# A change to a kernel

A Trainium2 kernel in Tile. Each change is traced through the code before it is run; then its result is given, and at the end why.

## The inputs

From the reference program:

~~~python
D_MODEL = 1024
BATCH = 1
SEQ = 512
DEPTH = 1
D_MIX = D_MODEL
D_HYENA = D_MIX // 2
D_ATTN = D_MIX - D_HYENA
HEAD_DIM = 64
N_HEADS = D_ATTN // HEAD_DIM
HYENA_ORDER = 2
SHORT_CONV = 3
FILTER_EMB = 33
FILTER_BANDS = (FILTER_EMB - 1) // 2
FILTER_WIDTH = 64
N_DIRS = 2
DECAY_TARGET = 1e-2
FAST_DECAY_PCT = 0.3
SLOW_DECAY_PCT = 1.5
DILATED_PATTERNS = ((128, 1), (512, 4), (2048, 16))
D_FF = 2816
RMS_EPS = 1e-6
NEG_INF = -1e30
kernel_name = "hybrid_hyena_dilated_attn_macaron_block"
_drawn_inputs = setup_inputs
def setup_inputs(seed: int = 0) -> dict:
    key = jax.random.key(seed)
    ks = jax.random.split(key, 32)
    f32 = jnp.float32
    nrm = lambda k, shape, s: jax.random.normal(k, shape, f32) * s
    gain = lambda k, n: 1.0 + 0.02 * jax.random.normal(k, (n,), f32)
    D, F = D_MODEL, D_FF
    return {
        "x": jax.random.normal(ks[0], (BATCH, SEQ, D), f32),
        "ffn1_norm_g": gain(ks[1], D),
        "ffn1_w_gate": nrm(ks[2], (D, F), D ** -0.5),
        "ffn1_w_up": nrm(ks[3], (D, F), D ** -0.5),
        "ffn1_w_down": nrm(ks[4], (F, D), F ** -0.5),
        "mix_norm_g": gain(ks[5], D),
        "w_in": nrm(ks[6], (D, 3 * D_HYENA + 3 * D_ATTN), D ** -0.5),
        "hy_conv_w": nrm(ks[7], (SHORT_CONV, 3 * D_HYENA), SHORT_CONV ** -0.5),
        "hy_conv_b": nrm(ks[8], (3 * D_HYENA,), 0.02),
        "hy_filt_w1": nrm(ks[9], (FILTER_EMB, FILTER_WIDTH), FILTER_EMB ** -0.5),
        "hy_filt_b1": nrm(ks[10], (FILTER_WIDTH,), 0.1),
        "hy_filt_w2": nrm(ks[11], (FILTER_WIDTH, FILTER_WIDTH), FILTER_WIDTH ** -0.5),
        "hy_filt_b2": nrm(ks[12], (FILTER_WIDTH,), 0.1),
        "hy_filt_w3": nrm(ks[13], (FILTER_WIDTH, FILTER_WIDTH), FILTER_WIDTH ** -0.5),
        "hy_filt_b3": nrm(ks[14], (FILTER_WIDTH,), 0.1),
        "hy_filt_w_out": nrm(ks[15], (FILTER_WIDTH, HYENA_ORDER * N_DIRS * D_HYENA), 0.1 * FILTER_WIDTH ** -0.5),
        "hy_filt_freq": 1.0 + 0.1 * jax.random.normal(ks[16], (FILTER_WIDTH,), f32),
        "hy_filt_skip": nrm(ks[17], (HYENA_ORDER, D_HYENA), 0.5),
        "hy_out_norm_g": gain(ks[18], D_HYENA),
        "attn_out_norm_g": gain(ks[19], D_ATTN),
        "w_out": nrm(ks[20], (D_MIX, D), D_MIX ** -0.5),
        "ffn2_norm_g": gain(ks[21], D),
        "ffn2_w_gate": nrm(ks[22], (D, F), D ** -0.5),
        "ffn2_w_up": nrm(ks[23], (D, F), D ** -0.5),
        "ffn2_w_down": nrm(ks[24], (F, D), F ** -0.5),
        "final_norm_g": gain(ks[25], D),
    }
def setup_inputs(seed=0):
    import zlib
    import numpy as np
    out = dict(_drawn_inputs(seed))
    spreads = {}
    factors = {'ffn1_norm_g': 4.625,
     'hy_out_norm_g': 6.678,
     'attn_out_norm_g': 5.939,
     'ffn2_norm_g': 8.0,
     'final_norm_g': 2.796}
    for name, (base, spread) in spreads.items():
        noise = np.random.default_rng([zlib.crc32(name.encode()), seed]).standard_normal(out[name].shape)
        drawn = base * np.exp(spread * noise) if base else spread * noise
        out[name] = __import__('jax').numpy.asarray(drawn.astype(out[name].dtype))
    for name, factor in factors.items():
        out[name] = (out[name] * factor).astype(out[name].dtype)
    return out
~~~

## The kernel

This version passes the check below.

~~~python
import math
from contextlib import ExitStack
import numpy as np
import concourse.bass as bass
import concourse.tile as tile
from concourse import mybir
from concourse.masks import make_identity
from concourse._compat import with_exitstack
F32 = mybir.dt.float32
F32R = mybir.dt.float32r
AF = mybir.ActivationFunctionType
ALU = mybir.AluOpType
PSUM = bass.MemoryType.PSUM
DRAM = bass.MemoryType.DRAM
P = 128
S = 512
D = 1024
DT = D // P
FF = 2816
FT = FF // P
HALF = FT // 2
C = 512
CT = C // P
HD = 64
NH = 8
EPS = 1e-6
BIG = 1e30
PAIRS = ((0, 2), (1, 3))
EMB = 33
FW = 64
CW = 256
NG1, NGM, NGH, NGA, NG2, NGF, NCW, NCB = 0, 8, 16, 20, 24, 32, 40, 76
NCOL = 88
WR, WB, HQ, SB, UC, ZB, X1B = 2, 3, 3, 3, 3, 3, 3
TWO_PI = 2.0 * math.pi
SLOW = 1.1
class Ctx:
    pass
class Event:
    t = None
class Merge:
    def __init__(self):
        self.clk = {"P": 0.0, "V": 0.0}
        self.live = []
        self.now = 0.0
        self.n = 0
    def spawn(self, gen, prio):
        self.n += 1
        s = [prio, self.n, gen, self.now, None]
        self.live.append(s)
        self._step(s)
    def fire(self, ev):
        ev.t = self.now
    def _step(self, s):
        s[4] = next(s[2], None)
        if s[4] is None:
            self.live.remove(s)
    def run(self):
        while self.live:
            best = None
            for s in list(self.live):
                req = s[4]
                while req is not None and req[0] == "W" and req[1].t is not None:
                    s[3] = self.now = max(s[3], req[1].t)
                    self._step(s)
                    req = s[4]
                if req is None or req[0] == "W":
                    continue
                key = (max(s[3], self.clk[req[0]]), s[0], s[1])
                if best is None or key < best[0]:
                    best = (key, s)
            if best is None:
                if not self.live:
                    break
                if any(s[4][0] != "W" or s[4][1].t is not None for s in self.live):
                    continue
                raise RuntimeError("streams wait for each other")
            (start, _, _), s = best
            req = s[4]
            cost = req[1] * (SLOW if req[0] == "V" else 1.0)
            self.clk[req[0]] = start + cost
            s[3] = self.now = start + cost + (req[2] if len(req) > 2 else 0.4)
            self._step(s)
def mm3(nc, ps, lhs, rhs, start, stop):
    (lh, ll), (rh, rl) = lhs, rhs
    nc.tensor.matmul(ps, lh, rh, start=start, stop=False)
    nc.tensor.matmul(ps, lh, rl, start=False, stop=False)
    nc.tensor.matmul(ps, ll, rh, start=False, stop=stop)
def wblk(w, i, n=P):
    return w[0][:, i * n:(i + 1) * n], w[1][:, i * n:(i + 1) * n]
class Weights:
    def __init__(self, g, srcs):
        self.g, self.srcs = g, srcs
        self.raw, self.hi, self.lo, self.i = {}, {}, {}, 0
    def load(self, i):
        if i < len(self.srcs) and i not in self.raw:
            self.raw[i] = self.g.wp.tile([P, 1024], F32, tag="wr", name="wr", bufs=WR)
            self.g.nc.sync.dma_start(self.raw[i], self.srcs[i])
    def high(self, i):
        if i < len(self.srcs) and i not in self.hi:
            self.load(i)
            self.hi[i] = self.g.wp.tile([P, 1024], F32R, tag="wh", name="wh", bufs=WB)
            self.g.nc.scalar.activation(self.hi[i], self.raw[i], AF.Copy)
    def low(self, i):
        if i < len(self.srcs) and i not in self.lo:
            self.high(i)
            self.lo[i] = self.g.wp.tile([P, 1024], F32R, tag="wl", name="wl", bufs=WB)
            self.g.nc.vector.tensor_tensor(out=self.lo[i], in0=self.raw[i],
                                           in1=self.hi[i].bitcast(F32), op=ALU.subtract)
    def take(self):
        i = self.i
        self.i += 1
        for j in range(i, i + WB - 1):
            self.low(j)
        self.high(i + WB - 1)
        return self.hi[i], self.lo[i]
    def tick(self):
        self.low(self.i + WB - 2)
        for j in range(self.i + WB - 1, self.i + WB - 1 + WR):
            self.load(j)
def gained(g, src, col):
    nc = g.nc
    hi = g.wp.tile([P, S], F32R, tag="xh", name="xh", bufs=DT)
    lo = g.wp.tile([P, S], F32R, tag="xl", name="xl", bufs=DT)
    sc = g.cols[:, col:col + 1]
    nc.scalar.activation(hi, src, AF.Copy, scale=sc)
    nc.vector.scalar_tensor_tensor(out=lo, in0=src, scalar=sc, in1=hi.bitcast(F32),
                                   op0=ALU.mult, op1=ALU.subtract)
    return hi, lo
class SumSq:
    def __init__(self, g):
        self.g, self.acc, self.last = g, None, None
    def add(self, src, last=False):
        g = self.g
        if self.acc is None:
            self.acc = g.wp.tile([P, S], F32, tag="ssq", name="ssq", bufs=2)
            g.nc.scalar.activation(self.acc, src, AF.Square)
            return
        sq = g.wp.tile([P, S], F32, tag="sq", name="sq", bufs=2)
        g.nc.scalar.activation(sq, src, AF.Square)
        if last:
            self.last = sq
        else:
            g.nc.gpsimd.tensor_tensor(out=self.acc, in0=self.acc, in1=sq, op=ALU.add)
    def rstd(self, n, lag, res, m=None, ev=None, keep=True):
        g, nc = self.g, self.g.nc
        yield "V", 0.0, lag
        yield "P", 1.7
        pc = psum(g, "pc")
        parts = [t for t in (self.acc, self.last) if t is not None]
        for b in range(4):
            for i, t in enumerate(parts):
                nc.tensor.matmul(pc[:, b:b + 1], t[:, b * P:(b + 1) * P], g.ones[:, 0:1],
                                 start=i == 0, stop=i == len(parts) - 1)
        yield "V", 0.7, 2.0
        std = g.wp.tile([P, 4], F32, tag="std", name="std", bufs=2)
        nc.scalar.activation(std, pc[:, 0:4], AF.Sqrt, bias=g.eps, scale=1.0 / n)
        rc = g.wp.tile([P, 4], F32, tag="rc", name="rc", bufs=2)
        nc.vector.reciprocal(rc, std)
        dg = g.wp.tile([P, S], F32, tag="sq", name="dg", bufs=2)
        for b in range(4):
            nc.vector.tensor_scalar_mul(dg[:, b * P:(b + 1) * P], g.ident, rc[:, b:b + 1])
        yield "P", 0.9
        pb = psum(g, "pb")
        nc.tensor.matmul(pb, g.ones, dg, start=True, stop=True)
        res["rc"], res["rb"] = rc, pb
        if keep:
            yield "V", 0.0, 0.9
            res["rb"] = g.wp.tile([P, S], F32, tag="rb", name="rb", bufs=2)
            nc.scalar.copy(res["rb"], pb)
        if ev is not None:
            m.fire(ev)
def psum(g, name):
    return g.ps.tile([P, S], F32, tag="ps", name=name)
def ffn(g, m, fp, xg, nrm, nev, done):
    nc = g.nc
    evs = {}
    def evac(ft, pg, pu, ev):
        yield "W", nev
        yield "V", 2.4, 1.0
        rb = nrm["rb"]
        z = fp.tile([P, S], F32, tag="z", name="z", bufs=2)
        u = fp.tile([P, S], F32, tag="u", name="u", bufs=2)
        nc.vector.tensor_tensor(out=z, in0=pg, in1=rb, op=ALU.mult)
        nc.scalar.activation(z, z, AF.Silu)
        nc.vector.tensor_tensor(out=u, in0=pu, in1=rb, op=ALU.mult)
        nc.vector.tensor_tensor(out=u, in0=u, in1=z, op=ALU.mult)
        hi = fp.tile([P, S], F32R, tag="gh", name="gh", bufs=HALF)
        lo = fp.tile([P, S], F32R, tag="gl", name="gl", bufs=HALF)
        nc.scalar.activation(hi, u, AF.Copy)
        nc.vector.tensor_tensor(out=lo, in0=u, in1=hi.bitcast(F32), op=ALU.subtract)
        gt[ft] = (hi, lo)
        m.fire(ev)
    def devac(d, ps, last):
        yield "V", 0.7
        nc.vector.scalar_tensor_tensor(out=g.x[d], in0=ps, scalar=0.5, in1=g.x[d],
                                       op0=ALU.mult, op1=ALU.add)
        if last:
            yield "V", 0.7, 1.0
            done(d)
    gt = {}
    for h in range(2):
        for f in range(HALF):
            pgu = []
            for _ in range(2):
                yield "V", 0.0, 0.0
                wc = g.w.take()
                ps = psum(g, "pgu")
                for k in range(DT):
                    if k == 3:
                        yield "V", 1.15, 0.0
                        g.w.tick()
                    if k % 2 == 0:
                        yield "P", 1.3, 0.0
                    mm3(nc, ps, wblk(wc, k), xg[k], k == 0, k == DT - 1)
                pgu.append(ps)
            ev = evs[h, f] = Event()
            m.spawn(evac(f, *pgu, ev), 0)
        wc, used = None, 8
        for d in range(DT):
            ps = psum(g, "pd")
            for k in range(HALF):
                if used == 8:
                    yield "V", 0.0, 0.0
                    wc, used = g.w.take(), 0
                if used == 3:
                    yield "V", 1.15, 0.0
                    g.w.tick()
                if d == 0:
                    yield "W", evs[h, k]
                yield "P", 0.65, 0.0
                mm3(nc, ps, wblk(wc, used), gt[k], k == 0, k == HALF - 1)
                used += 1
            m.spawn(devac(d, ps, h == 1), 0)
def split_tab(g, pool, name, src):
    nc = g.nc
    raw = g.wp.tile([P, 1024], F32, tag="wr", name="tabraw", bufs=WR)
    nc.sync.dma_start(raw, src)
    hi = pool.tile([P, 1024], F32R, tag=name + "h", name=name + "h", bufs=1)
    lo = pool.tile([P, 1024], F32R, tag=name + "l", name=name + "l", bufs=1)
    nc.scalar.activation(hi, raw, AF.Copy)
    nc.vector.tensor_tensor(out=lo, in0=raw, in1=hi.bitcast(F32), op=ALU.subtract)
    return hi, lo
def sin_layer(g, pool, out, ps, n, b, fr):
    nc = g.nc
    a = pool.tile([P, S], F32, tag="ff", name="fa", bufs=1)
    t = pool.tile([P, S], F32, tag="dec", name="ft", bufs=1)
    nc.vector.tensor_scalar(out=a[:n], in0=ps[:n], scalar1=b, scalar2=fr, op0=ALU.add, op1=ALU.mult)
    magic = 12582912.0
    nc.vector.tensor_scalar(out=t[:n], in0=a[:n], scalar1=1.0 / TWO_PI, scalar2=magic,
                            op0=ALU.mult, op1=ALU.add)
    nc.vector.tensor_scalar_add(t[:n], t[:n], -magic)
    c1 = 6.28125
    c2 = float(np.float32(np.round((TWO_PI - c1) * 2.0 ** 21) / 2.0 ** 21))
    c3 = float(np.float32(TWO_PI - c1 - c2))
    for c in (c1, c2, c3):
        nc.vector.scalar_tensor_tensor(out=a[:n], in0=t[:n], scalar=-c, in1=a[:n],
                                       op0=ALU.mult, op1=ALU.add)
    nc.vector.tensor_scalar(out=a[:n], in0=a[:n], scalar1=3.1415925, scalar2=-3.1415925,
                            op0=ALU.min, op1=ALU.max)
    nc.scalar.activation(out[:n], a[:n], AF.Sin)
def filters(g, pool, tpool, a):
    nc = g.nc
    yield "V", 2.3, 6.0
    g.ftab = split_tab(g, tpool, "ftab", a["ftab"])
    g.itab = split_tab(g, tpool, "itab", a["itab"])
    fq = pool.tile([P, 4], F32, tag="fq", name="fq", bufs=1)
    nc.sync.dma_start(fq, a["fcol"])
    zt = pool.tile([P, S], F32, tag="fr", name="zt", bufs=1)
    nc.sync.dma_start(zt[:EMB], a["zpos"])
    w1 = pool.tile([P, FW], F32, tag="w1", name="w1", bufs=1)
    nc.sync.dma_start(w1[:EMB], a["fw1"])
    w2 = pool.tile([P, 3 * FW], F32, tag="w2", name="w2", bufs=1)
    nc.sync.dma_start(w2[:FW], a["fw23"])
    yield "P", 0.9
    ps = psum(g, "pf")
    nc.tensor.matmul(ps[:FW], w1[:EMB], zt[:EMB], start=True, stop=True)
    yield "V", 4.0, 6.0
    h1 = pool.tile([P, S], F32, tag="fr", name="h1", bufs=1)
    sin_layer(g, pool, h1, ps, FW, fq[:FW, 1:2], fq[:FW, 0:1])
    yield "P", 0.9
    ps = psum(g, "pf")
    nc.tensor.matmul(ps[:FW], w2[:FW, 0:FW], h1[:FW], start=True, stop=True)
    yield "V", 4.0, 6.0
    h2 = pool.tile([P, S], F32, tag="fr", name="h2", bufs=1)
    sin_layer(g, pool, h2, ps, FW, fq[:FW, 2:3], fq[:FW, 0:1])
    yield "P", 0.9
    ps = psum(g, "pf")
    nc.tensor.matmul(ps, w2[:FW, FW:3 * FW], h2[:FW], start=True, stop=True)
    yield "V", 4.0, 6.0
    h3 = pool.tile([P, S], F32, tag="fr", name="h3", bufs=1)
    sin_layer(g, pool, h3, ps, P, fq[:, 3:4], fq[:, 0:1])
    yield "V", 1.0, 2.0
    nc.vector.memset(h3[FW:P, 0:1], 0.0)
    hs = [pool.tile([P, S], F32R, tag=f"hd{i}", name=f"hd{i}", bufs=1) for i in range(4)]
    nc.scalar.activation(hs[0], h3, AF.Copy)
    nc.vector.tensor_tensor(out=hs[1], in0=h3, in1=hs[0].bitcast(F32), op=ALU.subtract)
    for i in range(2):
        nc.scalar.copy(hs[2 + i][0:FW], hs[i][0:FW].bitcast(F32))
        nc.scalar.mul(hs[2 + i][FW:P], hs[i][FW:P].bitcast(F32), -1.0)
    for o in range(2):
        wr = pool.tile([P, C], F32, tag="fr", name="fwr", bufs=1)
        nc.sync.dma_start(wr, a["fwo"][o])
        yield "V", 0.0, 4.0
        wh = pool.tile([P, C], F32R, tag="fwh", name="fwh", bufs=1)
        wl = pool.tile([P, C], F32R, tag="fwl", name="fwl", bufs=1)
        yield "V", 0.6, 1.0
        nc.scalar.activation(wh, wr, AF.Copy)
        nc.vector.tensor_tensor(out=wl, in0=wr, in1=wh.bitcast(F32), op=ALU.subtract)
        sk = pool.tile([P, C], F32, tag="fr", name="sk", bufs=1)
        nc.sync.dma_start(sk[0:1], a["skip"][:, o * C:(o + 1) * C])
        acc = {}
        for r in range(4):
            dec = pool.tile([P, C], F32, tag="dec", name="dec", bufs=1)
            nc.sync.dma_start(dec, a["decay"][r])
            for i in range(2):
                yield "P", 0.65
                ps = psum(g, "pf")
                b = slice(r * P, (r + 1) * P)
                mm3(nc, ps, (hs[2 * i][:, b], hs[2 * i + 1][:, b]), (wh, wl), True, True)
                yield "V", 1.2, 1.2
                f = pool.tile([P, C], F32, tag="ff", name="ff", bufs=1)
                nc.vector.tensor_tensor(out=f, in0=ps, in1=dec, op=ALU.mult)
                if r == 0 and i == 0:
                    nc.vector.scalar_tensor_tensor(out=f[0:1], in0=sk[0:1], scalar=1.0 / 512.0,
                                                   in1=f[0:1], op0=ALU.mult, op1=ALU.add)
                fh = pool.tile([P, C], F32R, tag="fh", name="fh", bufs=1)
                fl = pool.tile([P, C], F32R, tag="fl", name="fl", bufs=1)
                nc.scalar.activation(fh, f, AF.Copy)
                nc.vector.tensor_tensor(out=fl, in0=f, in1=fh.bitcast(F32), op=ALU.subtract)
                for ii in ((i,) if r % 2 == 0 else (i, 1 - i)):
                    yield "P", 0.65
                    ps = psum(g, "pf")
                    t = slice((2 * r + ii) * P, (2 * r + ii + 1) * P)
                    mm3(nc, ps, (g.ftab[0][:, t], g.ftab[1][:, t]), (fh, fl), True, True)
                    yield "V", 0.6
                    hp = lambda n: pool.tile([P, C], F32, tag="H", name="H" + n, bufs=8)
                    if r in (0, 1):
                        acc[r, i, ii] = hp("a")
                        nc.scalar.copy(acc[r, i, ii], ps)
                        continue
                    d = acc[r - 2, i, ii]
                    if i == ii:
                        s = acc[i, ii, r - 2, "s"] = hp("s") if r == 2 else d
                        nc.vector.tensor_tensor(out=s, in0=d, in1=ps, op=ALU.add)
                    if i != ii or r == 2:
                        nc.vector.tensor_tensor(out=d, in0=d, in1=ps, op=ALU.subtract)
        hd = g.hdram[o]
        def put(row, slot, src):
            for h in range(2):
                nc.sync.dma_start(hd[row, h][:, slot * CW:(slot + 1) * CW], src[:, h * CW:(h + 1) * CW])
        for i, row, slot, op, u, v in (
                (0, 0, 0, ALU.add, (0, 0, 0, "s"), (0, 0, 1, "s")),
                (1, 1, 1, ALU.add, (1, 1, 0, "s"), (1, 1, 1, "s")),
                (0, 0, 1, ALU.subtract, (0, 0, 0, "s"), (0, 0, 1, "s")),
                (1, 2, 1, ALU.subtract, (1, 1, 0, "s"), (1, 1, 1, "s")),
                (0, 3, 0, ALU.add, (0, 0, 0), (1, 0, 1)),
                (1, 4, 1, ALU.add, (0, 1, 1), (1, 1, 0)),
                (0, 3, 1, ALU.subtract, (0, 0, 0), (1, 0, 1)),
                (1, 4, 0, ALU.subtract, (1, 1, 0), (0, 1, 1))):
            yield "V", 0.6, 2.0
            ho = pool.tile([P, C], F32, tag=("ff", "dec")[i], name="ho", bufs=1)
            nc.vector.tensor_tensor(out=ho, in0=acc[u], in1=acc[v], op=op)
            put(row, slot, ho)
            if row in (1, 2):
                hn = pool.tile([P, C], F32, tag="hn", name="hn", bufs=1)
                nc.scalar.mul(hn, ho, -1.0)
                put(row, 0, hn)
def conv_tile(g, pool, ps, ft, out):
    nc = g.nc
    u = pool.tile([P, S], F32, tag="ur", name="ur", bufs=3)
    nc.vector.tensor_tensor(out=u, in0=ps, in1=g.nm["rb"], op=ALU.mult)
    w = [g.cols[:, NCW + 12 * i + ft:NCW + 12 * i + ft + 1] for i in range(3)]
    nc.scalar.activation(out, u, AF.Identity, scale=w[1], bias=g.cols[:, NCB + ft:NCB + ft + 1])
    for i, (o0, o1, u0) in ((0, (128, 512, 0)), (0, (1, 128, 384)),
                            (2, (0, 384, 128)), (2, (384, 511, 1))):
        nc.vector.scalar_tensor_tensor(out=out[:, o0:o1], in0=u[:, u0:u0 + o1 - o0], scalar=w[i],
                                       in1=out[:, o0:o1], op0=ALU.mult, op1=ALU.add)
def split_to(g, hi, lo, src):
    g.nc.scalar.activation(hi, src, AF.Copy)
    g.nc.vector.tensor_tensor(out=lo, in0=src, in1=hi.bitcast(F32), op=ALU.subtract)
def to_time(g, srcs, pr):
    ps = psum(g, "ptr")
    for rr in range(2):
        for c in range(2):
            b = PAIRS[pr][rr]
            g.nc.tensor.transpose(ps[:, rr * CW + c * P: rr * CW + (c + 1) * P],
                                  srcs[c][:, b * P:(b + 1) * P], g.ident)
    return ps
def spectrum(g, pool, z, hsrc, half, m, free, freed):
    nc, v = g.nc, g.nc.vector
    tt = lambda o, a, b, op: v.tensor_tensor(out=o, in0=a, in1=b, op=op)
    ADD, SUB, MUL = ALU.add, ALU.subtract, ALU.mult
    xt = lambda n: pool.tile([P, 2 * CW], F32, tag="X", name="X" + n, bufs=8)
    lo_, hi_ = slice(0, CW), slice(CW, 2 * CW)
    def fwd(r):
        zz = z[r % 2]
        b = slice((r // 2) * CW, (r // 2 + 1) * CW)
        ps = psum(g, "pfw")
        for i in range(2):
            t = slice((2 * r + i) * P, (2 * r + i + 1) * P)
            mm3(nc, ps[:, i * CW:(i + 1) * CW], (g.ftab[0][:, t], g.ftab[1][:, t]),
                (zz[0][:, b], zz[1][:, b]), True, True)
        return ps
    yield "P", 1.3
    p0, p2 = fwd(0), fwd(2)
    yield "W", free
    yield "V", 1.2
    d, s = xt("d"), xt("s")
    nc.scalar.copy(d, p0)
    tt(s, d, p2, ADD)
    tt(d, d, p2, SUB)
    yield "P", 1.3
    p1, p3 = fwd(1), fwd(3)
    yield "V", 1.3
    t, e = xt("t"), xt("e")
    nc.scalar.copy(t, p1)
    tt(e, t, p3, SUB)
    tt(t, t, p3, ADD)
    def hload(row):
        h = pool.tile([P, 2 * CW], F32, tag="hq", name="hq", bufs=HQ)
        nc.sync.dma_start(h, hsrc[row, half])
        return h
    v3 = lambda x: x.rearrange("p (i c) -> p i c", i=2)
    swap = lambda x: v3(x)[:, ::-1, :]
    h02 = hload(0)
    y = {}
    for q, op in ((0, ADD), (2, SUB)):
        hi = hload(1 + q // 2)
        yield "V", 2.4
        x = xt("x")
        tt(x, s, t, op)
        m1, m2 = xt("m1"), xt("m2")
        tt(v3(m1), v3(x), h02[:, (q // 2) * CW:(q // 2 + 1) * CW].unsqueeze(1).to_broadcast([P, 2, CW]), MUL)
        tt(v3(m2), swap(x), v3(hi), MUL)
        tt(m1, m1, m2, ADD)
        y[q] = m1
    ha, hb = hload(3), hload(4)
    yield "V", 1.2
    xa = xt("xa")
    tt(v3(xa), v3(d), swap(e), ADD)
    tt(v3(d), v3(d), swap(e), SUB)
    xb = d
    yield "V", 1.8
    m1, m2 = xt("m1"), xt("m2")
    tt(m1, xa, ha, MUL)
    tt(v3(m2), swap(xb), v3(hb), MUL)
    tt(m1, m1, m2, ADD)
    ya = m1
    yield "V", 1.8
    m1, m2 = xt("m1"), xt("m2")
    tt(v3(m1), v3(xb), swap(ha), MUL)
    tt(v3(m2), swap(xa), swap(hb), MUL)
    tt(m1, m1, m2, SUB)
    yb = m1
    yield "V", 1.2
    f, p = xt("f"), xt("p")
    tt(f, y[0], y[2], ADD)
    tt(p, ya, yb, ADD)
    def parts(a, b):
        out = []
        for op in (ADD, SUB):
            s = xt("so")
            tt(v3(s), v3(a), b, op)
            sh = pool.tile([P, 2 * CW], F32R, tag="Sh", name="Sh", bufs=SB)
            nc.scalar.activation(sh, s, AF.Copy)
            out.append((s, sh))
        yield "V", 1.2, 0.2
        res = []
        for s, sh in out:
            sl = pool.tile([P, 2 * CW], F32R, tag="Sl", name="Sl", bufs=SB)
            tt(sl, s, sh.bitcast(F32), SUB)
            res.append(tuple((sh[:, b], sl[:, b]) for b in (lo_, hi_)))
        return res
    yield "V", 1.2
    s0, s2 = yield from parts(f, v3(p))
    yield "S", 0, {0: s0, 2: s2}
    yield "V", 1.2
    tt(y[0], y[0], y[2], SUB)
    tt(ya, ya, yb, SUB)
    yield "V", 1.2
    s1, s3 = yield from parts(y[0], swap(ya))
    m.fire(freed)
    yield "S", 1, {1: s1, 3: s3}
def back(g, sp, pr):
    ps = psum(g, "pbk")
    for rr in range(2):
        r = PAIRS[pr][rr]
        for i in range(2):
            t = slice((2 * r + i) * P, (2 * r + i + 1) * P)
            mm3(g.nc, ps[:, rr * CW:(rr + 1) * CW], (g.itab[0][:, t], g.itab[1][:, t]),
                sp[r][i], i == 0, i == 1)
    return ps
class Mixer:
    def __init__(self, g, m, hp, mid, xg):
        self.g, self.m, self.hp, self.mid, self.xg = g, m, hp, mid, xg
        self.conv = {}
        self.nev = Event()
        self.cev = [Event() for _ in range(12)]
        self.zev = [[Event() for _ in range(2)] for _ in range(2)]
        self.x1ev = [Event() for _ in range(2)]
        self.z = [[None, None], [None, None]]
        self.x1 = [[None, None], [None, None]]
        self.yh = [None] * 4
        self.qk = {}
        self.v = [None] * 4
        self.ssh = SumSq(g)
        self.lock = [Event() for _ in range(5)]
        self.lock[0].t = 0.0
    def proj(self, fts):
        g, nc = self.g, self.g.nc
        for ft in fts:
            yield "V", 0.0, 0.0
            wc = g.w.take()
            ps = psum(g, "pp")
            for k in range(DT):
                if k == 3:
                    yield "V", 1.15, 0.0
                    g.w.tick()
                if k % 2 == 0:
                    yield "P", 1.3, 0.0
                mm3(nc, ps, wblk(wc, k), self.xg[k], k == 0, k == DT - 1)
            self.m.spawn(self.evac(ft, ps), 2)
    def evac(self, ft, ps):
        g, nc = self.g, self.g.nc
        yield "W", self.nev
        if ft < 12:
            yield "V", 0.6, 1.0
            out = (self.hp.tile([P, S], F32, tag="uc", name="uc", bufs=UC) if ft < 8 else
                   self.mid.tile([P, S], F32, tag="yh", name="yh", bufs=4))
            yield "V", 1.6
            conv_tile(g, self.hp, ps, ft, out)
            self.conv[ft] = out
            self.m.fire(self.cev[ft])
            return
        yield "V", 0.65
        t = self.mid.tile([P, S], F32, tag="qk", name="qk", bufs=8)
        if ft < 16:
            nc.vector.scalar_tensor_tensor(out=t, in0=ps, scalar=-0.125, in1=g.nm["rb"],
                                           op0=ALU.mult, op1=ALU.mult)
        else:
            nc.vector.tensor_tensor(out=t, in0=ps, in1=g.nm["rb"], op=ALU.mult)
        self.qk[ft] = t
    def vproj(self):
        g, nc = self.g, self.g.nc
        pv = [psum(g, "pv") for _ in range(4)]
        for c in range(4):
            yield "V", 0.0, 0.0
            wc = g.w.take()
            for k in range(2):
                if k == 1:
                    yield "V", 1.15, 0.0
                    g.w.tick()
                kt = 2 * c + k
                for b in range(4):
                    if b % 2 == 0:
                        yield "P", 1.3, 0.0
                    s = slice(b * P, (b + 1) * P)
                    mm3(nc, pv[b], (self.xg[kt][0][:, s], self.xg[kt][1][:, s]), wblk(wc, k, C),
                        kt == 0, kt == DT - 1)
        yield "W", self.nev
        for b in range(4):
            self.v[b] = self.mid.tile([P, S], F32, tag="v", name="v", bufs=4)
            nc.scalar.activation(self.v[b], pv[b], AF.Copy, scale=g.nm["rc"][:, b:b + 1])
    def gemms(self):
        yield from self.proj(range(0, 4))
        yield from self.proj(range(4, 8))
        yield from self.vproj()
        yield from self.proj(range(12, 20))
        yield from self.proj(range(8, 12))
    def times(self, half, first):
        g, hp = self.g, self.hp
        src = []
        for c in range(2):
            ft = (0 if first else 4) + 2 * half + c
            yield "W", self.cev[ft]
            src.append(self.conv[ft])
        for pr in range(2):
            yield "P", 0.9
            ps = to_time(g, src, pr)
            yield "V", 0.6
            if first:
                zh = hp.tile([P, S], F32R, tag="zh", name="zh", bufs=ZB)
                zl = hp.tile([P, S], F32R, tag="zl", name="zl", bufs=ZB)
                split_to(g, zh, zl, ps)
                self.z[half][pr] = (zh, zl)
                self.m.fire(self.zev[half][pr])
            else:
                t = hp.tile([P, S], F32, tag="x1", name="x1", bufs=X1B)
                g.nc.scalar.copy(t, ps)
                self.x1[half][pr] = t
        if not first:
            self.m.fire(self.x1ev[half])
    def chain(self, half):
        g, nc, hp = self.g, self.g.nc, self.hp
        yield "W", self.zev[half][0]
        yield "W", self.zev[half][1]
        zn = [None, None]
        for req in spectrum(g, hp, self.z[half], g.hdram[0], half, self.m,
                            self.lock[half], self.lock[half + 1]):
            if req[0] != "S":
                yield req
                continue
            _, pr, sp = req
            yield "P", 1.3
            ps = back(g, sp, pr)
            yield "W", self.x1ev[half]
            yield "V", 0.6
            f = hp.tile([P, S], F32, tag="ur", name="zf", bufs=3)
            nc.vector.tensor_tensor(out=f, in0=ps, in1=self.x1[half][pr], op=ALU.mult)
            yield "V", 0.6
            zh = hp.tile([P, S], F32R, tag="zh", name="zh", bufs=ZB)
            zl = hp.tile([P, S], F32R, tag="zl", name="zl", bufs=ZB)
            split_to(g, zh, zl, f)
            zn[pr] = (zh, zl)
        yt = [None, None]
        for req in spectrum(g, hp, zn, g.hdram[1], half, self.m,
                            self.lock[half + 2], self.lock[half + 3]):
            if req[0] != "S":
                yield req
                continue
            _, pr, sp = req
            yield "P", 1.3
            ps = back(g, sp, pr)
            yield "V", 0.1, 0.8
            yt[pr] = hp.tile([P, S], F32, tag="ur", name="yt", bufs=3)
            nc.scalar.copy(yt[pr], ps)
        for c in range(2):
            yield "W", self.cev[8 + 2 * half + c]
            yield "P", 0.9
            ps = psum(g, "pyt")
            for b in range(4):
                nc.tensor.transpose(
                    ps[:, b * P:(b + 1) * P],
                    yt[b % 2][:, (b // 2) * CW + c * P:(b // 2) * CW + (c + 1) * P], g.ident)
            yield "V", 0.6
            t = self.conv[8 + 2 * half + c]
            nc.vector.tensor_tensor(out=t, in0=ps, in1=t, op=ALU.mult)
            self.yh[2 * half + c] = t
            self.ssh.add(t)
class Attention:
    def __init__(self, g, m, vp, mid, mx, a):
        self.g, self.m, self.vp, self.mid, self.mx, self.a = g, m, vp, mid, mx, a
        self.ya = [None] * 4
        self.ssa = SumSq(g)
        self.vev, self.pev = Event(), [Event() for _ in range(4)]
        self.hev = [Event() for _ in range(NH)]
        self.tev = [Event() for _ in range(NH)]
        self.st = {}
    def prep_v(self):
        vp = self.vp
        self.vh, self.vl = [], []
        for b in range(4):
            yield "V", 0.6, 0.8
            vh = vp.tile([P, S], F32R, tag="uc" if b < 3 else "hq", name="vh", bufs=3)
            vl = vp.tile([P, S], F32R, tag="x1" if b < 3 else "hq", name="vl", bufs=3)
            split_to(self.g, vh, vl, self.mx.v[b])
            self.vh.append(vh)
            self.vl.append(vl)
        self.m.fire(self.vev)
    def prep_qk(self):
        nc, vp = self.g.nc, self.vp
        for pr in range(4):
            if pr > 0:
                yield "W", self.hev[2 * pr - 2]
            q, k = self.mx.qk[12 + pr], self.mx.qk[16 + pr]
            qs, kh, kl = ([vp.tile([P, S], F32R, tag="zl" if e else "zh", name=f"{n}{e}", bufs=ZB)
                           for e in range(2)] for n in ("qs", "kh", "kl"))
            for e in range(2):
                mm, o = slice(e * HD, (e + 1) * HD), slice((1 - e) * HD, (2 - e) * HD)
                yield "V", 1.2, 1.2
                nc.scalar.activation(qs[e][mm], q[mm], AF.Copy)
                nc.scalar.activation(kh[e][mm], k[mm], AF.Copy)
                nc.vector.tensor_tensor(out=qs[e][o], in0=q[mm], in1=qs[e][mm].bitcast(F32),
                                        op=ALU.subtract)
                nc.vector.tensor_tensor(out=kl[e][mm], in0=k[mm], in1=kh[e][mm].bitcast(F32),
                                        op=ALU.subtract)
                nc.gpsimd.dma_start(kh[e][o], kh[e][mm])
                nc.gpsimd.dma_start(kl[e][o], kl[e][mm])
            yield "V", 0.0, 3.0
            self.st[pr] = (qs, kh, kl)
            self.m.fire(self.pev[pr])
    def head(self, h):
        g, nc, vp, a = self.g, self.g.nc, self.vp, self.a
        pr, e = h // 2, h % 2
        if h > 1:
            yield "W", self.tev[h - 2]
        yield "W", self.pev[pr]
        qs, kh, kl = (t[e] for t in self.st[pr])
        pes, dgs = [None] * 4, vp.tile([P, S], F32, tag="ur", name="dga", bufs=3)
        left = [4]
        ev = Event()
        def soft(b, ps, pe):
            yield "V", 0.6, 1.0
            mn = vp.tile([P, 1], F32, tag="mn", name="mn", bufs=8)
            nc.vector.tensor_tensor_reduce(out=pe, in0=ps, in1=pe, scale=1.0, scalar=3e38,
                                           op0=ALU.add, op1=ALU.min, accum_out=mn)
            dn = vp.tile([P, 1], F32, tag="dn", name="dn", bufs=8)
            nc.scalar.activation(pe, pe, AF.Exp, bias=mn, scale=-1.0, accum_out=dn)
            yield "V", 0.25
            nc.vector.reciprocal(dn, dn)
            nc.vector.tensor_scalar_mul(dgs[:, b * P:(b + 1) * P], g.ident, dn)
            pes[b] = pe
            left[0] -= 1
            if left[0] == 0:
                self.m.fire(ev)
        tiles = [vp.tile([P, S], F32, tag="X", name="pe", bufs=8) for _ in range(4)]
        for b, pe in enumerate(tiles):
            nc.sync.dma_start(pe, a["negb"][h, b])
        yield "V", 0.0, 3.0
        for b, pe in enumerate(tiles):
            yield "P", 0.43, 0.0
            ps = psum(g, "pqk")
            lq = qs[:, b * P:(b + 1) * P]
            nc.tensor.matmul(ps, lq, kh, start=True, stop=False)
            nc.tensor.matmul(ps, lq, kl, start=False, stop=True)
            self.m.spawn(soft(b, ps, pe), h)
        self.m.fire(self.hev[h])
        yield "W", ev
        yield "W", self.vev
        po = psum(g, "po")
        def trans(j):
            ps = psum(g, "ppt")
            for b in range(4):
                nc.tensor.matmul(ps[:, b * P:(b + 1) * P], pes[b][:, j * P:(j + 1) * P],
                                 dgs[:, b * P:(b + 1) * P], start=True, stop=True)
            return ps
        for j in range(4):
            yield "P", 0.9
            ps = trans(j)
            if j == 3:
                self.m.fire(self.tev[h])
            yield "V", 0.6, 0.6
            th = vp.tile([P, S], F32R, tag="Sh", name="th", bufs=SB)
            tl = vp.tile([P, S], F32R, tag="Sl", name="tl", bufs=SB)
            split_to(g, th, tl, ps)
            yield "P", 0.65
            vs = slice(pr * P, (pr + 1) * P)
            mm3(nc, po, (self.vh[j][:, vs], self.vl[j][:, vs]), (th, tl), j == 0, j == 3)
        yield "V", 0.1, 0.8
        if e == 0:
            self.ya[pr] = self.mid.tile([P, S], F32, tag="qk", name="ya", bufs=8)
        t = self.ya[pr]
        mm = slice(e * HD, (e + 1) * HD)
        nc.scalar.copy(t[mm], po[mm])
        if e == 1:
            self.ssa.add(t, last=pr == 3)
            self.yag[pr] = gained(g, t, NGA + pr)
            self.m.fire(self.aev[pr])
    def out(self, done):
        g, m, vp = self.g, self.m, self.vp
        nc = g.nc
        self.yag, self.aev = [None] * 4, [Event() for _ in range(4)]
        yhg = []
        for i, t in enumerate(self.mx.yh):
            yield "V", 0.7
            yhg.append(gained(g, t, NGH + i))
        rh, ra, hev, aev = {}, {}, Event(), Event()
        m.spawn(self.mx.ssh.rstd(C, 1.0, rh, m, hev), 20)
        def evac(d, ps, r, ev, last):
            yield "W", ev
            yield "V", 1.2
            t = vp.tile([P, S], F32, tag="hq", name="wt", bufs=HQ)
            nc.vector.tensor_tensor(out=t, in0=ps, in1=r["rb"], op=ALU.mult)
            nc.vector.tensor_tensor(out=g.x[d], in0=g.x[d], in1=t, op=ALU.add)
            if last:
                done(d)
        for part in range(2):
            yg, r, ev = (yhg, rh, hev) if part == 0 else (self.yag, ra, aev)
            for d in range(DT):
                if d % 2 == 0:
                    yield "V", 0.0, 0.0
                    wc = g.w.take()
                else:
                    yield "V", 1.15, 0.0
                    g.w.tick()
                ps = psum(g, "pw")
                for k in range(CT):
                    if part and d == 0:
                        yield "W", self.aev[k]
                    yield "P", 0.65, 0.0
                    mm3(nc, ps, wblk(wc, 4 * (d % 2) + k), yg[k], k == 0, k == CT - 1)
                if part and d == 0:
                    m.spawn(self.ssa.rstd(C, 1.0, ra, m, aev), 0)
                m.spawn(evac(d, ps, r, ev, part == 1), 0)
@with_exitstack
def body(ctx: ExitStack, tc: tile.TileContext, a: dict, out: bass.AP):
    nc = tc.nc
    g = Ctx()
    g.nc = nc
    pool = lambda n, **k: tc.tile_pool(name=n, bufs=1, **k)
    over = dict(reuse_waits="tile")
    g.ps = ctx.enter_context(tc.tile_pool(name="ps", bufs=8, space=PSUM))
    g.wp = ctx.enter_context(pool("wp"))
    dp = ctx.enter_context(pool("dp", space=DRAM))
    g.hdram = [dp.tile([5, 2, P, 2 * CW], F32, tag=f"hd{o}", name=f"hdram{o}") for o in range(2)]
    g.w = Weights(g, [w for n in "1" for w in ffn_weights(a, n)] + mixer_weights(a)
                  + [w for n in "2" for w in ffn_weights(a, n)])
    g.x = [g.wp.tile([P, S], F32, tag=f"x{d}", name=f"x{d}") for d in range(DT)]
    g.cols = g.wp.tile([P, NCOL], F32, tag="cols", name="cols")
    nc.scalar.dma_start(g.cols, a["cols"])
    g.w.load(0)
    for d in range(DT):
        (nc.scalar if d % 2 else nc.sync).dma_start(g.x[d], a["xT"][d])
    g.w.load(1)
    warm = g.wp.tile([P, 1], F32, tag="warm", name="warm")
    nc.gpsimd.memset(warm, 0.0)
    nc.scalar.activation(warm, warm, AF.Silu)
    g.ident = g.wp.tile([P, P], F32, tag="ident", name="ident")
    make_identity(nc, g.ident)
    g.ones = g.wp.tile([P, P], F32, tag="ones", name="ones")
    nc.vector.memset(g.ones, 1.0)
    g.eps = g.wp.tile([P, 1], F32, tag="eps", name="eps")
    nc.vector.memset(g.eps, EPS)
    right = ExitStack()
    tp = right.enter_context(pool("tp", side="right", **over))
    with pool("f1", **over) as fp, pool("fl", side="right", **over) as flp:
        xg, ss = [], SumSq(g)
        g.w.low(0)
        for d in range(DT):
            xg.append(gained(g, g.x[d], NG1 + d))
        m = Merge()
        n1, nev, ssm = {}, Event(), SumSq(g)
        def norm1():
            for d in range(DT):
                yield "V", 0.0, 1.2
                ss.add(g.x[d])
            yield from ss.rstd(D, 1.5, n1, m, nev)
        xgm = []
        def done1(d):
            ssm.add(g.x[d], last=d == DT - 1)
            xgm.append(gained(g, g.x[d], NGM + d))
        m.spawn(ffn(g, m, fp, xg, n1, nev, done1), 1)
        m.spawn(norm1(), 0)
        m.spawn(filters(g, flp, tp, a), 2)
        m.run()
    mid = right.enter_context(pool("mid", side="right", **over))
    with pool("m1", **over) as hp:
        mx = Mixer(g, m, hp, mid, xgm)
        gem = mx.gemms()
        m.spawn(gem, 5)
        g.nm = {}
        m.spawn(ssm.rstd(D, 3.0, g.nm, m, mx.nev), 0)
        for half in range(2):
            m.spawn(mx.times(half, True), 3)
            m.spawn(mx.chain(half), half)
            m.spawn(mx.times(half, False), 4)
        m.run()
        ss2 = SumSq(g)
        vp = hp
        at = Attention(g, m, vp, mid, mx, a)
        x2 = []
        def done(d):
            ss2.add(g.x[d], last=d == DT - 1)
            x2.append(gained(g, g.x[d], NG2 + d))
        m.spawn(at.prep_v(), 0)
        m.spawn(at.prep_qk(), 0)
        m.spawn(at.out(done), 20)
        for h in range(NH):
            m.spawn(at.head(h), h)
        m.run()
    right.close()
    with pool("f2", **over) as fp:
        ss3 = SumSq(g)
        n2, nev, n3 = {}, Event(), {}
        o = [None] * DT
        def done2(d):
            ss3.add(g.x[d], last=d == DT - 1)
            if d < DT - 1:
                nc.scalar.activation(g.x[d], g.x[d], AF.Copy, scale=g.cols[:, NGF + d:NGF + d + 1])
        m.spawn(ffn(g, m, fp, x2, n2, nev, done2), 1)
        m.spawn(ss2.rstd(D, 2.0, n2, m, nev), 0)
        m.run()
        m.spawn(ss3.rstd(D, 1.0, n3, keep=False), 0)
        m.run()
        for d in range(DT):
            o = fp.tile([P, S], F32, tag="z" if d % 2 else "u", name="o", bufs=2)
            if d < DT - 1:
                nc.vector.tensor_tensor(out=o, in0=g.x[d], in1=n3["rb"], op=ALU.mult)
            else:
                nc.vector.scalar_tensor_tensor(out=o, in0=g.x[d], scalar=g.cols[:, NGF + d:NGF + d + 1],
                                               in1=n3["rb"], op0=ALU.mult, op1=ALU.mult)
            (nc.sync if d % 2 else nc.scalar).dma_start(out[d], o)
def ffn_weights(a, n):
    for h in range(2):
        for f in range(h * HALF, (h + 1) * HALF):
            yield a[f"w{n}g"][f]
            yield a[f"w{n}u"][f]
        for c in range(HALF):
            yield a[f"w{n}d"][h * HALF + c]
def mixer_weights(a):
    win = lambda r: [a["win"][i] for i in r]
    return (win(range(0, 8)) + [a["winv"][c] for c in range(4)] + win(range(12, 20))
            + win(range(8, 12)) + [a["wout"][c] for c in range(8)])
def _order():
    return np.concatenate([np.arange(P) * 4 + r for r in range(4)])
def _constants():
    f = np.float32
    t = _order()
    k = np.arange(P)
    fwd = np.zeros((P, 8, P))
    inv = np.zeros((P, 8, P))
    for r in range(4):
        th = 2 * np.pi * ((2 * k[None, :] + 1) * (4 * np.arange(P)[:, None] + r) % 2048) / 2048
        fwd[:, 2 * r], fwd[:, 2 * r + 1] = np.cos(th), -np.sin(th)
        inv[:, 2 * r], inv[:, 2 * r + 1] = np.cos(th).T, -np.sin(th).T
    step = np.arange(S, dtype=f) / f(S - 1)
    lin = step.copy()
    lin[-1] = 1.0
    bands = (EMB - 1) // 2
    bs = np.arange(bands, dtype=f) / f(bands - 1)
    fr = f(1e-4) * (f(1.0) - bs) + f(bands - 1) * bs
    fr[-1] = bands - 1
    w = (f(2.0 * math.pi) * np.arange(S, dtype=f)) / f(S)
    ang = (fr[None, :] * w[:, None]).astype(f)
    z = np.concatenate([lin[:, None], np.cos(ang), -np.sin(ang)], axis=1).astype(f)
    lo, hi = math.log(1e-2) / 1.5, math.log(1e-2) / 0.3
    cs = np.arange(C, dtype=f) / f(C - 1)
    deltas = f(lo) * (f(1.0) - cs) + f(hi) * cs
    deltas[-1] = hi
    decay = np.exp(-lin[:, None] * np.abs(deltas)[None, :]).astype(f) / f(512.0)
    rel = np.abs(t[:, None] - t[None, :])
    mult = (rel <= 64) * 1 + ((rel % 4 == 0) & (rel <= 256)) * 1 + ((rel % 16 == 0) & (rel <= 1024)) * 1
    negb = np.empty((NH, S, S), f)
    for h in range(NH):
        slope = 2.0 ** (-8.0 * (h + 1) / NH)
        negb[h] = np.where(mult > 0, slope * rel - np.log(np.maximum(mult, 1)), BIG)
    return {
        "ftab": fwd.reshape(P, 8 * P).astype(f), "itab": inv.reshape(P, 8 * P).astype(f),
        "zpos": np.ascontiguousarray(z[t].T), "decay": decay[t].reshape(4, P, C),
        "negb": negb.reshape(NH, 4, P, S),
    }
def _layout(i):
    n = {k: np.asarray(v) for k, v in i.items()}
    t = _order()
    o = dict(_constants())
    o["xT"] = n["x"][0][t].T.reshape(DT, P, S)
    def stationary(w):
        k, m = w.shape
        return w.reshape(k // P, P, m // P, P).transpose(2, 1, 0, 3)
    def down(w):
        b = w.reshape(2, HALF, P, DT, P).transpose(0, 3, 1, 2, 4)
        b = b.reshape(2 * DT * HALF // 8, 8, P, P)
        return b.transpose(0, 2, 1, 3).reshape(-1, P, 1024)
    for f in ("1", "2"):
        o[f"w{f}g"] = stationary(n[f"ffn{f}_w_gate"]).reshape(FT, P, 1024)
        o[f"w{f}u"] = stationary(n[f"ffn{f}_w_up"]).reshape(FT, P, 1024)
        o[f"w{f}d"] = down(n[f"ffn{f}_w_down"])
    o["win"] = stationary(n["w_in"][:, :5 * C]).reshape(20, P, 1024)
    o["winv"] = n["w_in"][:, 5 * C:].reshape(4, 2, P, C).transpose(0, 2, 1, 3).reshape(4, P, 1024)
    wo = n["w_out"].reshape(2, CT, P, DT // 2, 2, P).transpose(0, 3, 2, 4, 1, 5)
    o["wout"] = wo.reshape(DT, P, 1024)
    col = lambda v: v.reshape(-1, P).T
    o["cols"] = np.concatenate(
        [col(n[k]) for k in ("ffn1_norm_g", "mix_norm_g", "hy_out_norm_g", "attn_out_norm_g",
                             "ffn2_norm_g", "final_norm_g")]
        + [col(n["hy_conv_w"][j]) for j in range(3)] + [col(n["hy_conv_b"])], axis=1)
    o["fcol"] = np.stack([np.concatenate([n[k], n[k]]) for k in
                          ("hy_filt_freq", "hy_filt_b1", "hy_filt_b2", "hy_filt_b3")], axis=1)
    o["fw1"] = n["hy_filt_w1"]
    o["fw23"] = np.concatenate([n["hy_filt_w2"], n["hy_filt_w3"], n["hy_filt_w3"]], axis=1)
    o["fwo"] = n["hy_filt_w_out"].reshape(FW, 2, 2, C).transpose(1, 2, 0, 3).reshape(2, P, C)
    o["skip"] = n["hy_filt_skip"].reshape(1, 2 * C)
    return {k: np.ascontiguousarray(v) for k, v in o.items()}
def kernel(**inputs):
    import concourse.bacc as bacc
    from concourse.bass_utils import run_bass_kernel_spmd
    arrays = _layout(inputs)
    nc = bacc.Bacc("TRN2", target_bir_lowering=False, num_devices=1)
    aps = {k: nc.dram_tensor(k, v.shape, mybir.dt.from_np(v.dtype), kind="ExternalInput").ap()
           for k, v in arrays.items()}
    out = nc.dram_tensor("out", (DT, P, S), F32, kind="ExternalOutput").ap()
    with tile.TileContext(nc) as tc:
        body(tc, aps, out)
    r = run_bass_kernel_spmd(nc, [arrays], core_ids=[0])
    got = np.asarray(r.results[0]["out"]).reshape(D, S).T
    y = np.empty((1, S, D), np.float32)
    y[0, _order()] = got
    return y
~~~

## The check

Each version is built for the chip and then run in the instruction-level simulator with its race detector on. The run must end, and the outputs must be finite and agree with the reference within bounds. A version can fail by a data race, a semaphore race, a deadlock, NaN or inf, wrong values, a read of memory that it has not written, or a refusal by the build. The simulator fills memory that was never written with NaN and refuses most reads of bytes that still belong to an earlier tile. Tile gives a tile its slot at its first write; tiles of one tag take their slots in the order in which the code first writes them, while other ready work may be reordered; a deadlock over slots is found when the kernel is built.

## Change 1, to the kernel above

~~~diff
--- before.py
+++ after.py
@@ -115,8 +115,10 @@
         self.high(i + WB - 1)
         return self.hi[i], self.lo[i]
     def tick(self):
-        self.low(self.i + WB - 2)
-        for j in range(self.i + WB - 1, self.i + WB - 1 + WR):
+        i = self.i
+        yield "V", 1.15
+        self.low(i + WB - 2)
+        for j in range(i + WB - 1, i + WB - 1 + WR):
             self.load(j)
 def gained(g, src, col):
     nc = g.nc
@@ -203,13 +205,11 @@
         for f in range(HALF):
             pgu = []
             for _ in range(2):
-                yield "V", 0.0, 0.0
                 wc = g.w.take()
                 ps = psum(g, "pgu")
                 for k in range(DT):
                     if k == 3:
-                        yield "V", 1.15, 0.0
-                        g.w.tick()
+                        m.spawn(g.w.tick(), 0)
                     if k % 2 == 0:
                         yield "P", 1.3, 0.0
                     mm3(nc, ps, wblk(wc, k), xg[k], k == 0, k == DT - 1)
@@ -221,11 +221,9 @@
             ps = psum(g, "pd")
             for k in range(HALF):
                 if used == 8:
-                    yield "V", 0.0, 0.0
                     wc, used = g.w.take(), 0
                 if used == 3:
-                    yield "V", 1.15, 0.0
-                    g.w.tick()
+                    m.spawn(g.w.tick(), 0)
                 if d == 0:
                     yield "W", evs[h, k]
                 yield "P", 0.65, 0.0
@@ -510,13 +508,11 @@
     def proj(self, fts):
         g, nc = self.g, self.g.nc
         for ft in fts:
-            yield "V", 0.0, 0.0
             wc = g.w.take()
             ps = psum(g, "pp")
             for k in range(DT):
                 if k == 3:
-                    yield "V", 1.15, 0.0
-                    g.w.tick()
+                    self.m.spawn(g.w.tick(), 0)
                 if k % 2 == 0:
                     yield "P", 1.3, 0.0
                 mm3(nc, ps, wblk(wc, k), self.xg[k], k == 0, k == DT - 1)
@@ -545,12 +541,10 @@
         g, nc = self.g, self.g.nc
         pv = [psum(g, "pv") for _ in range(4)]
         for c in range(4):
-            yield "V", 0.0, 0.0
             wc = g.w.take()
             for k in range(2):
                 if k == 1:
-                    yield "V", 1.15, 0.0
-                    g.w.tick()
+                    self.m.spawn(g.w.tick(), 0)
                 kt = 2 * c + k
                 for b in range(4):
                     if b % 2 == 0:
@@ -769,11 +763,9 @@
             yg, r, ev = (yhg, rh, hev) if part == 0 else (self.yag, ra, aev)
             for d in range(DT):
                 if d % 2 == 0:
-                    yield "V", 0.0, 0.0
                     wc = g.w.take()
                 else:
-                    yield "V", 1.15, 0.0
-                    g.w.tick()
+                    self.m.spawn(g.w.tick(), 0)
                 ps = psum(g, "pw")
                 for k in range(CT):
                     if part and d == 0:
@@ -832,7 +824,7 @@
             xgm.append(gained(g, g.x[d], NGM + d))
         m.spawn(ffn(g, m, fp, xg, n1, nev, done1), 1)
         m.spawn(norm1(), 0)
-        m.spawn(filters(g, flp, tp, a), 2)
+        m.spawn(filters(g, flp, tp, a), 0.5)
         m.run()
     mid = right.enter_context(pool("mid", side="right", **over))
     with pool("m1", **over) as hp:
~~~

### Trace

**Step 1. The diff, hunk by hunk.**
- `Weights.tick` becomes a generator: it captures `i = self.i`, yields `"V", 1.15`, then does `low(i + WB - 2)` and the loads. Tags `wr` (2), `wh`/`wl` (3).
- `ffn` gate/up loop: the `"V", 0.0, 0.0` yield before `take` goes, and the tick is spawned at priority 0. Tags as above, plus the code position of `pgu` tiles in tag `ps` (8 banks).
- `ffn` down loop: the same, for `pd`.
- `Mixer.proj`: the same, for `pp`.
- `Mixer.vproj`: the same, for `pv`.
- `Attention.out`: the V yields before `take` and the tick go, for `pw`.
- `body`: `filters` moves from priority 2 to 0.5. Tags `wr`, `ps`, and the `fl` and `tp` pools.

**Step 2. Generator plumbing.** Is any tick left unstarted or dropped? `spawn` calls `_step` at once, so `i` is captured at the spawn. `m.run()` continues until `live` is empty. Five call sites existed and all five now spawn. `out` has `m` as a local, and `proj` and `vproj` use `self.m`. Nothing is lost.

**Step 3. A late tick.** Take(0) makes low 0, low 1 and high 2, and leaves `self.i` = 1. Its tick does low(2), load 3, load 4. If take(1) comes first, it does low(2) and high(3), so the tick adds only load 4. `raw[4]` reuses the slot of `raw[2]`, whose last reader low(2) is already written. For a middle trip, take(20): low(22), load 23, load 24; two takes late, everything is in the dictionaries already. At the end, `i < len(self.srcs)` stops it. Ticks 20 and 21 swapped: low(23), load 24, load 25, and `raw[25]` follows `raw[23]`, already read by low(23). The `not in` guards close this.

**Step 4. `filters` at 0.5 and tag `wr`.** Take(0) now runs inside `spawn`. Then `norm1` goes (0, priority 0), then `filters` (0, 0.5), which writes both tables. `ftab` reuses `raw[1]`, fully read. `itab` reuses `raw[2]`, whose low(2) is written later but depends on no table. The old order also put the tables between take(0) and the first tick, since at V time 0 `filters` was picked before `ffn` reached k == 3. low(2) needs only `raw[2]`, `hi[2]` and a fresh third `wl` slot, so no cycle forms.

**Step 5. PSUM in the first FFN.** Can eight `pgu` tiles precede `pc` of the norm? `norm1` has priority 0 against 1. Eight adds at 1.2 plus lag 1.5 put `pc` near 11, while a `pgu` tile costs 4 × 1.3 = 5.2 of P. About three tiles exist by then. At equal start the norm wins on P by `key = (max(...), s[0], s[1])`. This closes.

**Step 6. Mixer.** `ssm.rstd` has priority 0 against 5, so `pc` and `pb` follow within two or three `pp` tiles. Afterwards `gemms` runs ahead of V. A `qk` evacuation needs only `rb` and one of eight `qk` slots, so those banks free themselves. Conv evacuations free their bank once `u` is written to `ur` (3). `uc` (3) waits for the transposes of `times`, and at most two of the eight conv tiles can then sit in banks beyond `ur`, next to two `pfw` tiles held by the lock. That is below eight. No cycle is found here.

**Step 7. `out`, part 0.** Each of the eight `d` trips now reads: take or spawned tick, `ps = psum(g, "pw")`, four times `yield "P", 0.65, 0.0` with `mm3`, then `m.spawn(evac(d, ps, r, ev, ...), 0)`. Apart from P there is no yield: `yield "W", self.aev[k]` stands under `if part and d == 0`. Each `evac` starts with `yield "W", ev`, here `hev`. It is the only reader of its `pw` bank and multiplies by `r["rb"]`.

Who fires `hev`? `m.spawn(self.mx.ssh.rstd(C, 1.0, rh, m, hev), 20)`, after the last PSUM use in it, `pb`. It needs `yield "V", 0.0, lag`, then `yield "P", 1.7`, then `pc`.

**Step 8. Who gets P first, `out` or this `rstd`?** Both have priority 20. `out` is spawned by `m.spawn(at.out(done), 20)` before it spawns `rstd` itself, so its number `s[1]` is smaller. After a P step of `out`, `clk["P"] = start + cost` and `s[3] = start + cost + 0.0`, so its next key begins exactly with `clk["P"]`. `rstd` has `max(s[3], clk["P"])`, which is never smaller.
- First trip, d = 0: `rstd` still owes its V step and lag 1.0; `out` issues.
- Middle trip, d = 4: with `rstd` ready on P, the keys are (clk, 20, n_out) and (clk, 20, n_rstd). `out` wins.
- Last trip, d = 7, k = 3: the same tie and the same winner.

A head of lower priority number may step between and advance `clk["P"]`, but both keys then start at the new clock. So all 32 P steps of part 0 come before `pc` is written in code. Formerly `out` left P for a V request at every `d`, and P could go to `rstd` in that gap; those yields are the removed ones.

**Step 9. The banks.** Tag `ps` has `bufs=8`, one 2 KiB bank each. Tiles receive slots in code order of first write. The order holds `pw0` ... `pw7`, with head tiles among them, and then `pc`. None of `pw0` to `pw7` can be released: each needs its `evac` multiply, that needs `rh["rb"]`, that needs `pb`, that needs `std` from `pc`. Once `pw7` has its slot, all eight banks are held; if an open head tile such as `po` holds one, `pw7` itself waits while that head's next `ppt` tile may stand after it. Either way `pc` gets no bank. Reordering ready work does not help, since `pc` may not overtake `pw7` within its tag.

**Step 10. Remaining places.** In part 1, `ssa.rstd` has priority 0 and beats `out` on P after one `pw` tile. In the second FFN, `ss2.rstd` has priority 0 against 1. In `out`, `x2[4]` waits for the slot of `yag[0]` in `xh` until the d = 7 matmuls, which do not read it. New operands: none. The weight path has no fault.

**Step 11. Forecast.** Late ticks and the moved filter stream should be harmless. The decisive fault is the equal-priority tie on P in `out`: eight unreleasable `pw` banks come before the `pc` tile that their release needs. The emission order is fixed by `Merge`, so the cycle does not hang on device timing. The build should find a slot deadlock before any value is computed.

Verdict before the run: it deadlocks (chance of passing: 6 in 100).

### Result

The version deadlocked.

~~~text
DeadlockException: Deadlock detected!
Tile pe_4872 (needed by I-4876, InstDMACopy from kernel.py::703) is waiting for a slot of tag 'X' of pool 'm1' (bufs=8); all of that tag's slots are held by pe_4595, pe_4596, pe_4597, pe_4598, pe_4604, pe_4605, pe_4606, pe_4607.
Tile qs0_4947 (needed by I-4956, InstActivation from kernel.py::666) is waiting for a slot of tag 'zh' of pool 'm1' (bufs=3); all of that tag's slots are held by kh0_4669, kl0_4671, qs0_4667.
Tile qs1_4948 (needed by I-4992, InstActivation from kernel.py::666) is waiting for a slot of tag 'zl' of pool 'm1' (bufs=3); all of that tag's slots are held by kh1_4670, kl1_4672, qs1_4668.
Tile ppt_4866 (needed by I-4867, InstMatmult from kernel.py::719) is waiting for a slot of tag 'ps' of pool 'ps' (bufs=8); all of that tag's slots are held by po_4749, po_4800, pw_4626, pw_4639, pw_4716, pw_4739, pw_4782, pw_4825.
Tile wh_5011 (needed by I-5012, InstActivation from kernel.py::103) is waiting for a slot of tag 'wh' (without tag= or offset=, a tile's tag is its name) of pool 'wp' (bufs=3); all of that tag's slots are held by wh_4714, wh_4780, wh_4899.
Tile wr_5638 (needed by I-5639, InstDMACopy from kernel.py::98) is waiting for a slot of tag 'wr' (without tag= or offset=, a tile's tag is its name) of pool 'wp' (bufs=2); all of that tag's slots are held by wr_4831, wr_5006.
If the tiles on a line above must be live at the same time, raise bufs= for their tag or give some of them another tag.
  line 965, in kernel: with tile.TileContext(nc) as tc:
~~~

## Trying a fix

Steps 7 to 9 found this fault. The second case of step 9 shows: tag `ps` (8 banks) is held by six `pw` tiles and two `po` tiles, so ppt_4866 waits. The repair must place `pc` and `pb` before part 0's `pw` tiles.

~~~diff
--- before.py
+++ after.py
@@ -751,5 +751,6 @@
             yhg.append(gained(g, t, NGH + i))
         rh, ra, hev, aev = {}, {}, Event(), Event()
-        m.spawn(self.mx.ssh.rstd(C, 1.0, rh, m, hev), 20)
+        m.spawn(self.mx.ssh.rstd(C, 1.0, rh, m, hev), 0)
+        yield "W", hev
         def evac(d, ps, r, ev, last):
             yield "W", ev
~~~

`out` now waits for `hev`, so `pc`, `pb` and the copy into `rb` precede every part 0 `pw` tile in code, and each `evac` can free its bank. Priority 0 keeps the norm from being starved by the heads. `pc` and `pb` depend on no head. Part 1 should have about four `pw` tiles before its own `pb`, below eight. The remaining risk is the later start of part 0 beside open `po` tiles, or a fault in the second FFN that the deadlock hid. Chance of passing: 82 in 100.

The patched version passed the check.

The run confirms that the build gets past the slot deadlock and that the outputs agree within bounds; the patched version was not run on a chip. The patch cures the fault for the check and keeps the spawned ticks. In code order it now puts all of part 0's projection after its norm. That is more order than the fault demands, and "must place" in the try is too strict: `pc` and `pb` need only be written while the tag's banks still suffice, and the passing kernel before the change had no wait that placed them ahead of every `pw` tile. Priority 0 and the wait were run only together, so neither is proven alone; no other printed place needs mending.

## Why change 1 failed

The deciding rule comes from the check: tiles of one tag are first written in the order in which the code writes them, so a late producer tile cannot pass the tiles that wait for its result. Before the change, the `yield "V", ...` requests before `take` and `tick` protected part 0: there `out` left P, and `rstd` could take it between `pw` tiles.

On a chip. The build stops while the instructions are being ordered, so no program exists and nothing reaches a chip.

The trace in hindsight. The verdict was right, and by the right cause: steps 7 to 9 decided it. Step 9's first picture, eight `pw` banks, which step 11 repeats, did not occur; its alternative is closer, since open `po` tiles share the banks, though the message names a `ppt` tile as the one that waits.

Step 3 is false in "`raw[4]` reuses the slot of `raw[2]`": by step 4 the two tables are written in tag `wr` between `raw[2]` and `raw[3]`, so `raw[4]` comes after `itab`'s raw tile. This does no harm, since the readers of that tile are written in `split_tab`.

Step 10's "after one `pw` tile" is too early: `ssa.rstd` first makes a V request with a lag of 1.0, so `out` starts the second `pw` tile of part 1 before `pc` is written.

Step 6's "at most two of the eight conv tiles" was a guess without a count. The patched version, which keeps the spawned ticks and `filters` at 0.5, settles the doubts of steps 3 to 6 for this check.

To carry over. When a change alters the order in which streams first write tiles of one tag, as removed yields do here, check that any tile of that tag which is needed to release the earlier ones is still written before the tag's slots run out. Where a scheduler such as `Merge` picks the streams, include its ties by priority and spawn number.
